# A change to a kernel

A Trainium2 kernel in raw Bass. Each change is traced through the code before it is run; then its result is given, and at the end why.

## The inputs

From the reference program:

~~~python
D_MODEL = 1024
BATCH = 1
SEQ = 256
DEPTH = 2
PLE_DIM = 256
HEAD_DIM = 128
MIX_WIDTH = D_MODEL
N_HEADS_A = MIX_WIDTH // (2 * HEAD_DIM)
A_QK_DIM = HEAD_DIM // 2
A_V_DIM = HEAD_DIM
N_HEADS_B = MIX_WIDTH // (2 * HEAD_DIM)
N_HEADS_C = MIX_WIDTH // HEAD_DIM
ROPE_THETA = 500000.0
ROPE_FRACTION = 4
QBLK = 128
DILATED_PATTERNS = ((128, 1), (512, 4), (2048, 16))
FORGET_BIAS_INIT = 2.0
RMS_EPS = 1e-6
N_EVEN = (DEPTH + 1) // 2
N_ODD = DEPTH // 2
A_QK_WIDTH = N_HEADS_A * 2 * A_QK_DIM
A_V_WIDTH = N_HEADS_A * A_V_DIM
B_WIDTH = N_HEADS_B * HEAD_DIM
EVEN_IN = 2 * A_QK_WIDTH + A_V_WIDTH + 3 * B_WIDTH + N_HEADS_B + MIX_WIDTH
ODD_IN = 4 * MIX_WIDTH
GRID_W = 64
CTX_LEN = 256
HEAD_DIM_2 = 64
A_HEADS = (D_MODEL // HEAD_DIM_2) // 2
A_KV_HEADS = 2
A_WIDTH = A_HEADS * HEAD_DIM_2
B_HEADS = (D_MODEL // HEAD_DIM_2) // 2
B_WIDTH_2 = B_HEADS * HEAD_DIM_2
DECAY_LORA = 64
ICLR_LORA = 64
GATE_LORA = 128
C_HEADS = D_MODEL // HEAD_DIM_2
C_KV_HEADS = 4
def setup_inputs(seed=0):
    out = dict(first_inputs(seed))
    for name, value in second_inputs(seed + 1).items():
        if name != "x":
            out[name + "_2"] = value
    return out
def setup_inputs(seed=0):
    import zlib
    import numpy as np
    out = dict(_drawn_inputs(seed))
    spreads = {}
    factors = {'norm_g': 4.308,
     'b_forget': 64.0,
     'qn_a': 8.0,
     'kn_a': 8.0,
     'qn_b': 8.0,
     'kn_b': 8.0,
     'lam_q1': 8.0,
     'lam_q2': 2.767,
     'subln_g': 8.0,
     'qn_c': 8.0,
     'kn_c': 8.0,
     'b_mod_2': 11.476,
     'q_gain_2': 64.0,
     'k_gain_2': 64.0,
     'rwkv_w2_2': 5.659,
     'rwkv_a0_2': 3.381,
     'rwkv_a2_2': 2.744,
     'rwkv_k_k_2': 64.0,
     'rwkv_k_a_2': 59.576,
     'rwkv_gn_w_2': 64.0,
     'rwkv_gn_b_2': 64.0,
     'sink_2': 177.449,
     'ctx_2': 5.187,
     'c_ctx_2': 5.608,
     'ffn_in_2': 4.73,
     'ffn_out_2': 4.756,
     'rwkv_r_k_2': 8.0,
     'odd_w_in_2': 8.0,
     'odd_w_out_2': 8.0}
    for name, (base, spread) in spreads.items():
        noise = np.random.default_rng([zlib.crc32(name.encode()), seed]).standard_normal(out[name].shape)
        drawn = base * np.exp(spread * noise) if base else spread * noise
        out[name] = __import__('jax').numpy.asarray(drawn.astype(out[name].dtype))
    for name, factor in factors.items():
        out[name] = (out[name] * factor).astype(out[name].dtype)
    return out
~~~

## The kernel

This version passes the check below. Parts that the changes do not touch are left out, as marked.

~~~python
from contextlib import ExitStack
import numpy as np
import concourse.bass as bass
from concourse import mybir
ALU = mybir.AluOpType
ACT = mybir.ActivationFunctionType
F32 = mybir.dt.float32
F32R = mybir.dt.float32r
I32 = mybir.dt.int32
AX_X = mybir.AxisListType.X
P = 128
D = 1024
KC = D // P
SEQ = 256
CTX = 256
TOK = SEQ + CTX
COLS = 256
TILE = KC * COLS
RING = 3
BANKS = 8
# ... lines 21 to 26 stand in the diff
D_FF = 2816
FFC = D_FF // P
C = 64
# ... lines 30 to 206 left out
        for what, later in (("rope", 12), ("stat", 10), ("root", 11), ("square", 9)):
# ... lines 208 to 244 left out
        for what, later in places:
# ... lines 246 to 253 left out
        self.flat, self.tok, self.gain, self.dim, self.scale, self.rope = flat, tok, gain, dim, scale, rope
# ... lines 255 to 266 left out
        for kind, tile, m, _ in mixer_halves(layer):
# ... lines 268 to 326 left out
        before = self.seen.get(name, 0)
        self.seen[name] = before + more
        return before
def build(nc, ins, out):
    order = weight_order()
    with ExitStack() as ctx:
# ... lines 333 to 335 left out
        def sem(name):
            if name not in sems:
                sems[name] = ctx.enter_context(nc.semaphore(name))
            return sems[name]
# ... lines 340 to 344 left out
        with ExitStack() as own:
            hn = sb("hn", [P, KC, TOK], F32, own)
# ... lines 347 to 349 left out
        mod_rows = sb("mod_rows", [P, 2, D])
# ... lines 351 to 356 left out
        rstd2 = sb("rstd2", [P, 2, TOK])
        rstd = rstd2[:, 0, :]
        tmp = sb("tmp", [P, TOK])
        sq2 = sb("sq2", [P, 2, TOK])
        rs2 = sb("rs2", [P, 2, TOK])
# ... lines 362 to 370 left out
        def param(name, k=0, n=1):
            a, _ = par_at[name]
            return par[:, a + k:a + k + n]
        ident, ones, blk = const("ident"), const("ones"), const("blk")
# ... lines 375 to 390 left out
        with ExitStack() as stack:
            common = phase("mix", {"const": f(two_n), "small": f(s2_n), "o": f(KC, TOK)}, stack)
            ph3 = phase("rec", {"r": f(4, TOK), "k": f(4, TOK), "v": f(4, TOK), "lora": f(3, TOK), "temps": f(8, TOK),
                                "own": f(4, 2 * TOK), "more": f(8, TOK), "bt1": f(4, TOK),
                                "vt": f(4, 512), "total": f(2, 2, 4, 4)})
            ph2 = phase("mix_in", {"before": f(15, TOK), "x_hi": parts_of_x, "x_lo": parts_of_x, "w_hi": parts_of_w, "w_lo": parts_of_w,
# ... lines 397 to 411 left out
        parts_out = out_halves(order)
# ... lines 413 to 420 left out
        def mixed_half(layer):
            return lambda n: (mixed[layer]["w_hi"][:, n % SPLITS], mixed[layer]["w_lo"][:, n % SPLITS])
# ... lines 423 to 426 left out
        y_sum = hn[:, 4:8, :]
        def pick(tensor, at, name):
# ... lines 429 to 434 left out
        def c2(name):
            return pick(ph2["const"], two_at, name)
# ... lines 437 to 471 left out
        after_in = order.index(("w_out_2e", 0, 0))
        free_slots = [ring[(after_in + k) % RING][:] for k in range(3)]
        kk = ph2["o"][:, 4:8, :]
        half_cols = [slice(0, SEQ), slice(SEQ, TOK)]
        def quarter(flat, n):
            return flat[:, n * 4 * SEQ:(n + 1) * 4 * SEQ].rearrange("p (m t) -> p m t", t=SEQ)
        def whole(tile):
            return quarter(tile.rearrange("p a b -> p (a b)"), 0)
        c_flat = c_silu[:].rearrange("p a b -> p (a b)")
        inc1, exc1 = quarter(c_flat, 0), quarter(c_flat, 1)
        inc1_chunks, exc1_chunks = (c_flat[:, k * 4 * SEQ:(k + 1) * 4 * SEQ].rearrange("p (n t) -> p n t", t=C) for k in range(2))
# ... lines 483 to 514 stand in the diff
        ROPE = {"a": (c1("perm_a"), ph1["rope"][:, 0, :], ph1["rope"][:, 1, :]),
                "c": (c1("perm_c"), ph1["rope"][:, 2, :], ph1["rope"][:, 3, :]),
                "pair": (c2("perm_pair"), c2("cos2"), c2("sin2")),
                "pair_w": (c4("perm_pair"), c4("cos2"), c4("sin2"))}
        def mask_of(table, t, parts, k0, k1):
            return table.rearrange("p (t n k) -> p t n k", t=2, n=2)[:, t, 0:parts, k0:k1]
        def units_of(kind):
# ... lines 522 to 533 left out
            elif kind == "fox":
                for g in range(2):
                    for t in range(2):
                        cols, keys = slice(t * P, (t + 1) * P), (t + 1) * P
                        sc, outs = [], []
                        for n, h in enumerate((2 * g, 2 * g + 1)):
                            sel = c1("sel").rearrange("p (h n) -> p h n", h=4)[0:4, h, :]
                            more = [(ph1["cum"][0:4, 1, cols], sel[:, 0:keys]), (sel[:, 0:P], ph1["cum"][0:4, 2, 0:keys])]
# ... lines 542 to 630 left out
        def readout(hf):
            for what in ("centre", "square", "root"):
                for g in range(2):
                    yield (what, hf, g)
            for g in range(2):
                yield ("normed", hf, g)
                yield ("affine", hf, g)
            for g in range(2):
                yield ("gate", hf, g)
        def recurrence_order():
            sums, products = decays(0)
            rates = [("rates", w, d, 0, g) for w in ("w2", "a2") for d in range(2) for g in range(2)]
            late = [("vt", 2), ("vt", 3), ("bonus", 1), ("vt", 0), ("vt", 1), *rates, ("bonus_in", 0), *sums[0], ("bonus", 0),
                    *sums[1][0:2], ("steps", 0, 0), ("exps", 0, 0), *sums[1][2:], *products[0][0:2], ("steps", 1, 0), ("exps", 1, 0),
# ... lines 645 to 657 stand in the diff
            return by_head(4 * (h % 2) + h // 2)
        def by_pair(h):
            return by_head(h // 2)
        eye8 = c2("eye64").unsqueeze(1).broadcast_to([P, 8, C])
# ... lines 662 to 667 left out
        def _(sp):
            for k in range(4):
                sp.dma_start(x[:, 2 * k:2 * k + 2, 0:SEQ], ins["x"][:, 2 * k:2 * k + 2, 0:SEQ]).then_inc(sem(f"x_in{k}"), 16)
                if k == 0:
                    sp.dma_start(base[:], ins["base"]).then_inc(sem("base_in"), 16)
            sp.dma_start(par[:], ins["params"]).then_inc(sem("params_in"), 16)
            for n in range(len(order)):
                if n == 1:
                    sp.dma_start(c_silu[:], ins["c"]).then_inc(sem("c_in"), 16)
                if n == RING:
# ... lines 678 to 684 stand in the diff
        def _(pool):
            pool.wait_ge(sem("x_in3"), 16)
            for n in range(2 * 2 * MOD_TILES):
# ... lines 688 to 691 left out
                pool.dma_start(mod_rows[:, n % 2, :], ins["mod_stream"][n]).then_inc(sem(f"mod_rows_in{n % 2}"), 16)
        @block.tensor
        def _(pe):
            turns, tally = Turns(), Tally()
            tile_no = [0]
# ... lines 697 to 702 left out
            def take_bank():
                b, use = turns.next()
                if use:
                    pe.wait_ge(bank_free[b], use)
                return psum[b], bank_full[b]
# ... lines 708 to 718 left out
            def release_tile(product=None):
                done_tiles[0] += 1
                last_product[0] = turns.n - 1 if product is None else product
            def first(mm):
                if done_tiles[0]:
                    mm.then_inc(sem("tile_used"), done_tiles[0])
                    done_tiles[0] = 0
# ... lines 726 to 754 left out
            def wait_normed(kc):
                pe.wait_ge(sem("normed"), tally.seen.get("normed", 0) - KC + kc + 1)
# ... lines 757 to 759 left out
            def project(name, layer, tok):
                o = ph4["o"] if layer else ph2["o"]
                for c in range(KC):
# ... lines 763 to 765 left out
                    bank, full = take_bank()
# ... lines 767 to 770 left out
                    for kc in range(KC):
# ... lines 772 to 775 left out
                        if kc == 0:
                            first(mm)
                    mm.then_inc(full, 1)
# ... lines 779 to 809 stand in the diff
                rows = by_head(d)
                bank, full = take_bank()
                pe.wait_ge(sem("lora_ready"), 1)
                for k in range(2):
                    m = 2 * g + k
                    mm = pe.matmul(bank[:, k * SEQ:(k + 1) * SEQ], s2(w)[rows, m * P:(m + 1) * P],
                                   ph3["lora"][rows, int(w == "a2"), half_cols[hf]], start=True, stop=True)
                mm.then_inc(full, 1)
            def blend(layer):
                halves, units = parts_of[layer], blend_units(layer)
                b_w = tally("w_split", len(halves))
                steps = blend_steps(layer)
                norms, scores = head_norms(steps), attention_pairs(units)
                b_r = tally("heads_roped", sum(st.rope is not None for st in steps))
# ... lines 824 to 827 left out
                def k_and_values():
                    (bank, full), (v_bank, v_full) = take_bank(), take_bank()
                    keep_busy(bank)
                    pe.wait_ge(sem("w_split"), b_w + 1)
                    tile_no[0] = halves[0].tile + 1
                    w = ring[halves[0].tile % RING]
                    high, low = mixed_half(layer)(0)
                    held["v"] = (turns.n - 1) % BANKS, (turns.n - 1) // BANKS
                    for kc in range(KC):
                        wait_normed(kc)
                        hi, lo = mixed[layer]["x_hi"][:, kc, :], mixed[layer]["x_lo"][:, kc, :]
# ... lines 839 to 850 left out
                def dense(n):
                    h = halves[n]
                    pe.wait_ge(sem("w_split"), b_w + n + 1)
# ... lines 854 to 858 left out
                    high, low = mixed_half(layer)(n)
                    for kc in range(KC):
                        wait_normed(kc)
                        hi, lo = mixed[layer]["x_hi"][:, kc, :], mixed[layer]["x_lo"][:, kc, :]
# ... lines 863 to 866 left out
                        if kc == 0 and n > 0:
                            mm.then_inc(sem("w_used"), 1)
# ... lines 869 to 915 left out
            def head_norms(steps):
                b_sq = tally("qk_squares", sum(st.gain is not None for st in steps))
                b_n = tally("qk_normed", sum(st.rope is not None and st.gain is not None for st in steps))
                def step(what, i):
# ... lines 920 to 931 left out
            def attention(us):
                n = len(us)
                b_p, b_t = tally("p_ready", n), tally("pT_ready", n)
                def step(i):
# ... lines 936 to 1111 left out
            def ffn(layer, which, tok):
                halves = halves_of[2 * layer + which]
                b_h, b_w = tally("hidden", FFC), tally("w_split", len(halves))
# ... lines 1115 to 1119 left out
                for kc in range(KC):
                    wait_normed(kc)
                    hi, lo = ph5["x_hi"][:, kc, 0:tok], ph5["x_lo"][:, kc, 0:tok]
                    for n, (bank, full) in enumerate(taken):
                        if kc == 0:
                            pe.wait_ge(sem("w_split"), b_w + n + 1)
# ... lines 1126 to 1133 left out
                        if n and kc == KC - 1:
                            mm.then_inc(sem("w_used"), 1)
# ... lines 1136 to 1138 left out
                for n, h in enumerate(halves):
                    if n < 2:
                        continue
                    pe.wait_ge(sem("w_split"), b_w + n + 1)
# ... lines 1143 to 1158 left out
                    for kc in range(h.nk):
# ... lines 1160 to 1163 left out
                        if h.kind == "out":
                            hi, lo, last = ph5["h_hi"][:, k, 0:tok], ph5["h_lo"][:, k, 0:tok], k == FFC - 1
                            if h.c == 0:
                                pe.wait_ge(sem("hidden"), b_h + k + 1)
                        else:
                            hi, lo, last = ph5["x_hi"][:, kc, 0:tok], ph5["x_lo"][:, kc, 0:tok], kc == KC - 1
# ... lines 1170 to 1173 left out
                        if kc == 0 and n > 0:
                            mm.then_inc(sem("w_used"), 1)
# ... lines 1176 to 1179 left out
            def recurrence():
                def two(t):
                    return t.rearrange("p (k t) -> p k t", k=2)
                def tokens_of_v(t):
                    bank, full = take_bank()
                    for m in range(4):
                        mm = pe.transpose(bank[:, m * P:(m + 1) * P], ph3["v"][:, m, t * P:(t + 1) * P], ident)
                    mm.then_inc(full, 1)
                def bonus(hf):
                    for g in range(2):
                        bank, full = take_bank()
                        pe.wait_ge(sem("bonus_in"), 2 - hf)
                        pe.matmul(two(bank[:, :]), blk, bonus_of[hf][:, 2 * g:2 * g + 2, :], start=True, stop=True).then_inc(full, 1)
                def read(what, hf, g):
                    n, pick = 2 * (1 - hf) + g, (slice(None), slice(2 * g, 2 * g + 2), half_cols[hf])
                    bank, full = take_bank()
                    if what == "centre":
                        pe.wait_ge(sem("y_ready"), 2 - hf)
                        pe.matmul(two(bank[:, :]), blk, y_sum[pick], start=True, stop=True).then_inc(full, 1)
                    elif what == "square":
                        pe.wait_ge(sem("y_squares"), n + 1)
                        pe.matmul(two(bank[:, :]), blk, homes[0]["lw"][hf][:, 2 * g:2 * g + 2, :], start=True, stop=True).then_inc(full, 1)
                    else:
                        for k in range(2):
                            m = 2 * g + k
                            mm = pe.matmul(bank[:, k * SEQ:(k + 1) * SEQ], s2("g2")[:, m * P:(m + 1) * P],
                                           ph3["lora"][:, 2, half_cols[hf]], start=True, stop=True)
                        mm.then_inc(full, 1)
# ... lines 1208 to 1211 left out
                def product_of(kind, i, d, lvl, bank):
                    way, mt = scan[d], scan[d]["mt"][i % 2]
                    if kind == "inner":
                        return bank, way["b"], way["m"], d, lambda t: t
                    if kind == "inverse":
                        return bank, mt, way["t1"], d, lambda t: blocks(t, lvl, d)
                    return bank, way["t1"], mt, 0, lambda t: blocks(t, lvl, 1 - d)
# ... lines 1219 to 1222 left out
                def step(what, i, *more):
# ... lines 1224 to 1233 left out
                    if what == "inner":
# ... lines 1235 to 1243 left out
                        own = product_of("inner", i, d, lvl, bank)
# ... lines 1245 to 1254 left out
                    if what == "outer":
# ... lines 1256 to 1258 left out
                        own = product_of("transposed", i, d, lvl, bank)
# ... lines 1260 to 1264 left out
                    if what == "products":
                        k, nth = more
                        if k == 0:
                            near, pair, far = (take_bank() for _ in range(3))
                            for g in range(4):
                                for c in range(2):
                                    rows = [by_head(nth ^ d) for d in range(2)]
                                    bt, kt = ([at_pair(d, name, pairs[d])[rows[d], g, by_head(c)] for d in range(2)] for name in ("bt", "kt"))
# ... lines 1273 to 1282 left out
                        for n in range((2, 2, 1)[k]):
                            for g in range(4):
                                for c in range(2):
                                    for d in range(2):
                                        bt, kt, lw, rt = (at_pair(d, name, pairs[d]) for name in ("bt", "kt", "lw", "rt"))
# ... lines 1288 to 1300 left out
                    state, xs, us = ([scan[d][name] for d in range(2)] for name in ("state", "x", "u"))
                    kt, rt = ([at_pair(d, name, pairs[d])[:, :, at[d]] for d in range(2)] for name in ("kt", "rt"))
                    for d in range(2):
# ... lines 1304 to 1310 left out
                        elif what == "state":
                            pe.wait_ge(sem(f"chunk_u{d}"), n + 1)
                            pe.wait_ge(sem(f"tok_ready{d}"), i + 1)
# ... lines 1314 to 1353 left out
                    else:
                        for h in range(8):
                            hr = by_head(h % 2)
                            for d in range(2):
# ... lines 1358 to 1363 stand in the diff
                                r = at[d]
                                pe.matmul(bank[d][hr, by_pair(h)], vt[r, pairs[d], by_head(h)], rkt[d][r, by_parity(h)],
                                          start=False, stop=False, skip_group_check=True)
# ... lines 1367 to 1372 left out
                for what, *how in recurrence_order():
                    if what == "scan":
                        step(*how)
# ... lines 1376 to 1379 left out
                    elif what == "bonus":
                        bonus(*how)
                    elif what in ("centre", "square", "gate"):
# ... lines 1383 to 1388 stand in the diff
            schedule(dict(
                start=start, norm=norm_and_count, blend=blend, project=project, project_parts=project_parts, mixer=mixer, leave=leave,
                barrier=barrier, ffn=ffn, recurrence=recurrence, store=store))
        @block.scalar
        def _(act):
            turns, tally = Turns(), Tally()
# ... lines 1395 to 1416 left out
            def project(name, layer, tok):
                for c in range(KC):
                    if c == 4:
                        sums.append(turns.next())
                    if c == KC - 2:
                        exp_and_ln()
# ... lines 1423 to 1439 stand in the diff
                        other_table()
                        act.wait_ge(sem("c_in"), 32)
                        nc.scalar.activation(c_silu[:], c_silu[:], ACT.Silu).then_inc(sem("c_silu_ready"), 1)
# ... lines 1443 to 1451 left out
            def rates(w, d, hf, g):
                other_table()
                bank, free = full_bank()
                to, bias = (sig, "w0") if w == "w2" else (rate, "a0")
# ... lines 1456 to 1474 left out
            def blend(layer):
                halves, units = parts_of[layer], blend_units(layer)
                used = tally("w_used", len(halves) - 1)
                norms, scores = head_norms(blend_steps(layer)), attention_pairs(units)
                def dense(n):
                    h = halves[n]
                    if h.kind == "shift":
                        bank, _ = full_bank()
                        shifted[h.c] = (turns.n - 1) % BANKS, (turns.n - 1) // BANKS
                        act.wait_ge(sem("keep_ready"), 1)
                        nc.scalar.activation(rec_chunks[h.c], bank[:, :], ACT.Copy, scale=keep[:, h.c:h.c + 1]).then_inc(sem("kept"), 1)
# ... lines 1486 to 1490 left out
                    else:
                        nc.scalar.activation(ph2[h.kind][:, h.c, :], bank[:, :], ACT.Copy).then_inc(free, 1)
                        wait_read(free)
                def values():
                    for half in range(2 if layer else 1):
                        bank, free = full_bank()
                        v = ph4["v"][:, 2 * half:2 * half + 2, :] if layer else ph2["v"][:, :, :]
                        nc.scalar.activation(v.rearrange("p t c -> p (t c)"), bank[:, :], ACT.Copy).then_inc(free, 1)
# ... lines 1499 to 1502 left out
                def lora():
# ... lines 1504 to 1506 left out
                    nc.scalar.activation(ph3["lora"][:, 0, :], ph3["lora"][:, 0, :], ACT.Tanh).then_inc(sem("lora_ready"), 1)
# ... lines 1508 to 1565 left out
            def split_high(halves, n, used, place=split_half, private=EARLY):
                h = halves[n]
                act.wait_ge(slot_loaded[h.tile % RING], 16 * (h.tile // RING + 1))
                if n >= SPLITS + private:
                    act.wait_ge(sem("w_used"), used + n - SPLITS + 1)
                nc.scalar.activation(place(n)[0][:, 0:h.nk, :], raw_half(h), ACT.Copy).then_inc(sem("w_hi_ready"), 1)
# ... lines 1572 to 1575 left out
                    act.wait_ge(sem("w_used"), used + n - LAST_SPLITS + 1)
# ... lines 1577 to 1739 left out
            def leave(layer):
                b_u, b_x = tally("gate_used", KC), tally("x_embedded", KC)
                for c in range(KC):
                    bank, free = full_bank()
                    nc.scalar.activation(hn[:, c, 0:SEQ], bank[:, 0:SEQ], ACT.Copy).then_inc(free, 1)
# ... lines 1745 to 1747 left out
                def embedded(c):
# ... lines 1749 to 1754 left out
                    nc.scalar.activation(squares[c % 4][:, 0:SEQ], hn[:, c, 0:SEQ], ACT.Square).then_inc(sem("squares"), 1)
# ... lines 1756 to 1769 left out
            def ffn(layer, which, tok):
# ... lines 1771 to 1773 left out
                act.wait_ge(sem("normed"), tally.seen["normed"])
# ... lines 1775 to 1779 left out
                for n, h in enumerate(halves):
# ... lines 1781 to 1790 left out
                    elif h.kind == "up":
                        turns.next()
                        act.wait_ge(sem("product_ready"), b_p + h.c + 1)
                        nc.scalar.activation(ph5["h_hi"][:, h.c, 0:tok], ffn_hidden[:, h.c % 2, 0:tok],
                                             ACT.Copy).then_inc(sem("hidden_hi"), 1)
# ... lines 1796 to 1806 left out
            def fetch_two():
                act.dma_start(ph2["const"][:], ins["two"]).then_inc(sem("two_in"), 16)
                act.dma_start(ph2["small"][:], ins["small_two"]).then_inc(sem("two_in"), 16)
            def fetch_window():
                act.dma_start(ph4["const"][:], ins["win"]).then_inc(sem("window_in"), 16)
            def recurrence():
                def tokens_of_v(t):
                    bank, free = full_bank()
                    nc.scalar.activation(ph3["vt"][:, t, :], bank[:, :], ACT.Copy).then_inc(free, 1)
                    wait_read(free)
                    act.nop().then_inc(sem("vt_ready"), 1)
                def read(what, hf, g):
                    n, pick = 2 * (1 - hf) + g, (slice(None), slice(2 * g, 2 * g + 2), half_cols[hf])
                    if what == "square":
                        turns.next()
                        act.wait_ge(sem("centred"), n + 1)
                        nc.scalar.activation(homes[0]["lw"][hf][:, 2 * g:2 * g + 2, :], y_sum[pick], ACT.Square).then_inc(sem("y_squares"), 1)
                    elif what == "root":
                        exp_and_ln()
                        root(root_r[g], root_v[g])
                    elif what == "affine":
                        act.wait_ge(sem("y_scaled"), n + 1)
                        for m in (2 * g, 2 * g + 1):
                            y = y_sum[:, m, half_cols[hf]]
# ... lines 1831 to 1834 left out
                def step(d, what, i, *more):
                    halves, way = wkv_halves(d), scan[d]
                    if what == "tokens":
                        if i >= 2:
                            act.wait_ge(sem(f"state_ready{d}"), 1 + 2 * (i - 1))
                        for dst in (way["ktok"][i % 2], way["btok"][i % 2]):
                            bank, free = full_bank()
                            nc.scalar.activation(dst, bank[:, :], ACT.Copy).then_inc(free, 1)
                            wait_read(free)
                        act.nop().then_inc(sem(f"tok_ready{d}"), 1)
                    elif what == "products" and more[0] == 0:
# ... lines 1846 to 1850 left out
                        if d == 0:
                            nc.scalar.activation(way["nt"][:, cols], bank[:, 0:256], ACT.Copy).then_inc(sem("nt_ready0"), 1)
                        else:
                            pair = bank[:, :].rearrange("p (n t) -> p n t", n=2)
                            nc.scalar.activation(ph3["temps"][:, 0:2, cols], pair, ACT.Copy).then_inc(free, 1)
# ... lines 1856 to 1858 left out
                    elif what == "inner":
# ... lines 1860 to 1865 left out
                        nc.scalar.activation(way["t1"], bank[:, :], ACT.Copy).then_inc(sem(f"inner_ready{d}"), 1)
                        act.wait_ge(sem(f"inner_ready{d}"), (LEVELS - 1) * i + lvl)
                        act.nop().then_inc(free, 1)
                    elif what == "x":
# ... lines 1870 to 1872 left out
                        nc.scalar.activation(way["x"][r, :], bank[r, :], ACT.Copy).then_inc(sem(f"chunk_x{d}"), 1)
                        act.wait_ge(sem(f"chunk_x{d}"), n + 1)
                        act.nop().then_inc(free, 1)
                    elif what == "u":
# ... lines 1877 to 1879 left out
                        nc.scalar.activation(way["u"][r, :], bank[r, :], ACT.Copy, scale=-1.0).then_inc(sem(f"chunk_u{d}"), 1)
                        act.wait_ge(sem(f"chunk_u{d}"), n + 1)
# ... lines 1882 to 1887 left out
                for what, *how in recurrence_order():
                    if what == "scan":
                        for d in range(2):
                            step(d, *how)
# ... lines 1892 to 1896 left out
                        exps(*how)
                    elif what == "vt":
                        tokens_of_v(*how)
# ... lines 1900 to 1905 stand in the diff
                        read(what, *how)
            def store():
                act.wait_ge(sem("normed"), tally.seen.get("normed", 0))
                act.dma_start(out, hn[:, :, 0:SEQ]).then_inc(sem("stored"), 16)
                act.wait_ge(sem("stored"), 16)
            def norm_counted(kind, which, tok, summed=None):
                tally("normed", KC)
# ... lines 1913 to 1918 left out
        def _(dve):
            turns, tally, side = Turns(), Tally(), Modulation()
# ... lines 1921 to 1988 left out
            def split_low(halves, n, place=split_half):
                h = halves[n]
                if n == 0:
                    split_base[0] = tally("w_hi_ready", len(halves))
                dve.wait_ge(sem("w_hi_ready"), split_base[0] + n + 1)
                high, low = place(n)
                V.tensor_tensor(low[:, 0:h.nk, :], raw_half(h), high[:, 0:h.nk, :].bitcast(F32),
                                ALU.subtract).then_inc(sem("w_split"), 1)
            def split_low_last(halves, n):
# ... lines 1998 to 2001 left out
                high, low = last_half(n)
                V.tensor_tensor(low[:, 0:h.nk // 2], raw_last(h), high[:, 0:h.nk // 2].bitcast(F32),
                                ALU.subtract).then_inc(sem("w_split"), 1)
            def norm(kind, which, tok, summed=None):
# ... lines 2006 to 2015 left out
                def low_part(kc):
                    dve.wait_ge(sem("x_hi_ready"), b_hi + kc + 1)
                    to = ph5 if kind == "split" else mixed[which[0]]
                    V.tensor_tensor(to["x_lo"][:, kc, 0:tok], hn[:, kc, 0:tok], to["x_hi"][:, kc, 0:tok].bitcast(F32),
                                    ALU.subtract).then_inc(sem("normed"), 1)
                for kc in range(KC):
                    if kind in ("split", "mixed"):
                        V.tensor_tensor(hn[:, kc, 0:tok], x[:, kc, 0:tok], rstd[:, 0:tok], ALU.mult).then_inc(sem("x_scaled"), 1)
# ... lines 2024 to 2048 left out
            def project(name, layer, tok):
                for c in range(KC):
                    if c == 4:
# ... lines 2052 to 2064 stand in the diff
                        split_low(parts_out, c + 1, mixed_half(0))
                    if c == 4:
                        sums.append(turns.next())
                    bank, free = full_bank()
                    gated_add(bank, free, 0, 5, c, tok)
            def summed_logs(d, hf, n):
                inc, exc = (homes[0]["rt"][hf], homes[0]["kt"][hf]) if d == 0 else (inc1, exc1)
                if n < 4:
                    dve.wait_ge(sem("sigmoids"), 8 * (1 - hf) + 4 * d + n + 1)
                    link(V.tensor_tensor_scan(inc[:, n, :], c2("reset")[:, 0:SEQ], sig[d][hf][:, n, :], 0.0, ALU.mult, ALU.add))
                elif d == 0:
                    link(V.tensor_tensor(exc, inc, sig[0][hf], ALU.subtract))
                    dve.nop().then_inc(sem("logs0"), 1)
                elif n == 4:
                    total = ph3["total"][:, 1, hf].rearrange("p m c -> p (m c)")
# ... lines 2080 to 2084 left out
            def decay(d, hf, n):
                cols = half_cols[hf]
                r, k, norm_k = (t[:, :, cols] for t in (ph3["r"], ph3["k"], kk))
                a, bt, step = rate[d][hf], homes[d]["bt"][hf], step_of[d][hf]
# ... lines 2089 to 2105 left out
            def bonus_in(hf):
                cols = half_cols[hf]
                for m in range(4):
                    last = V.scalar_tensor_tensor(bonus_of[hf][:, m, :], ph3["r"][:, m, cols], param("r_k", m), ph3["k"][:, m, cols],
# ... lines 2110 to 2148 left out
            def gated_add(bank, free, layer, v, c, tok):
                parts = [(0, slice(0, SEQ)), (1, slice(SEQ, TOK))][:tok // SEQ]
                for k, cols in parts:
                    last = V.scalar_tensor_tensor(x[:, c, cols], bank[:, cols], modv[:, layer, v, c, k:k + 1],
# ... lines 2153 to 2158 left out
            def head_norms(steps):
                def chunks(st, t):
                    return t.rearrange("p (c t) -> p c t", t=st.tok)
                def step(what, i):
# ... lines 2163 to 2390 left out
            def recurrence():
                def two(t):
                    return t.rearrange("p (k t) -> p k t", k=2)
# ... lines 2394 to 2398 left out
                def read(what, hf, g):
                    pick = (slice(None), slice(2 * g, 2 * g + 2), half_cols[hf])
                    y = y_sum[pick]
                    if what == "centre":
# ... lines 2403 to 2405 left out
                        V.scalar_tensor_tensor(y, two(bank[:, :]), -1.0 / 64, y, ALU.mult, ALU.add).then_inc(free, 1)
# ... lines 2407 to 2414 left out
                    elif what == "gate":
# ... lines 2416 to 2418 left out
                        V.tensor_tensor(ph3["o"][:, 4 + 2 * g:6 + 2 * g, half_cols[hf]], y, two(bank[:, :]), ALU.mult).then_inc(free, 1)
# ... lines 2420 to 2433 left out
                def step(d, what, i, *more):
                    way, st = scan[d], scan[d]["state"]
                    nt, m, mt, b = way["nt"], way["m"], way["mt"][i % 2], way["b"]
# ... lines 2437 to 2439 left out
                    elif what == "products":
# ... lines 2441 to 2453 left out
                                V.tensor_tensor(eight(b), eight(way["nt_for_b"]), wkv_mask(d, 1), ALU.mult)
# ... lines 2455 to 2457 left out
                        else:
                            parts = (((way["kkt"], LEVELS + 1), (way["rkt"], LEVELS + 2)), ((way["rbt"], LEVELS + 2),))[k - 1]
                            for n, (dst, mask) in enumerate(parts):
                                last = V.tensor_tensor(four(dst[i % 2][:, cols]), four(bank[:, 256 * n:256 * n + 256]),
# ... lines 2462 to 2475 left out
                            V.tensor_tensor(eight(b), eight(way["nt_for_b"]), wkv_mask(d, lvl + 1), ALU.mult)
# ... lines 2477 to 2504 left out
                for what, *how in recurrence_order():
                    if what == "scan":
                        for d in range(2):
                            step(d, *how)
                    elif what in ("rates", "sums", "decay", "bonus_in"):
                        feature(what, *how)
                    elif what == "vt":
# ... lines 2512 to 2517 stand in the diff
                        read(what, *how)
            quiet = lambda *a, **k: None
# ... lines 2520 to 2610 left out
~~~

## The check

Each version is built for the chip and then run in the instruction-level simulator with its race detector on. The run must end, and the outputs must be finite and agree with the reference within bounds. A version can fail by a data race, a semaphore race, a deadlock, NaN or inf, wrong values, a read of memory that it has not written, or a refusal by the build. The simulator fills memory that was never written with NaN and refuses most reads of bytes that still belong to an earlier tile.

## Change 1, to the kernel above

~~~diff
--- before.py
+++ after.py
@@ -21,6 +21,7 @@
 SPLITS = 2
 LAST_SPLITS = 5
 EARLY = 3
+OUT_FIRST = 4
 WARM = 9
 PAIR_LAG = 2
 AHEAD = 3
@@ -483,32 +484,33 @@
         root_v, root_r = ([c_flat[:, 4 * SEQ * k + TOK * g:4 * SEQ * k + TOK * (g + 1)] for g in range(2)] for k in range(2))
         rate = [[quarter(free_slots[0], 1), whole(rs2[:, :, :])], [quarter(free_slots[1], 0), whole(ms2[:, :, :])]]
         own = [ph3["own"][:, k, :].rearrange("p (m t) -> p m t", t=SEQ) for k in range(4)]
-        homes = [{"rt": [own[0], quarter(mod_rows[:, 0, :], 0)], "kt": [own[1], quarter(mod_rows[:, 1, :], 0)],
-                  "lw": [own[2], whole(sq2[:, :, :])], "bt": [own[3], quarter(free_slots[0], 0)]},
+        homes = [{"rt": [own[2], quarter(mod_rows[:, 0, :], 0)], "kt": [own[3], quarter(mod_rows[:, 1, :], 0)],
+                  "lw": [own[0], whole(sq2[:, :, :])], "bt": [own[1], quarter(free_slots[0], 0)]},
                  {name: [t[:, :, cols] for cols in half_cols] for name, t in
                   (("rt", ph3["r"]), ("kt", kk), ("lw", ph3["k"]), ("bt", ph3["bt1"]))}]
-        sig = [[own[2], whole(rstd2[:, :, :])], [y_sum[:, :, 0:SEQ], whole(hn[:, 6:8, :])]]
+        sig = [[own[0], whole(rstd2[:, :, :])], [y_sum[:, :, 0:SEQ], whole(hn[:, 6:8, :])]]
         step_of = [homes[0]["lw"], sig[1]]
         bonus_of = [inc1, quarter(free_slots[0], 1)]
         def at_pair(d, name, pair):
             return homes[d][name][pair // 2][:, :, pair % 2 * P:(pair % 2 + 1) * P]
         two_of = lambda t: [t[:, 0, :], t[:, 1, :]]
-        idle = [tmp[:, :], *(ph3["temps"][:, k, :] for k in range(2, 8)), *(ph3["more"][:, k, :] for k in range(8)),
-                *(hn[:, k, :] for k in range(4)), c2("cos2"), c2("sin2"), *two_of(rs2), *two_of(rstd2),
-                *(free_slots[2][:, k * TOK:(k + 1) * TOK] for k in range(4)),
-                *(free_slots[1][:, k * TOK:(k + 1) * TOK] for k in range(2, 4))]
+        lasting = [*(hn[:, k, :] for k in range(4)), c2("cos2"), c2("sin2"), *two_of(rs2), *two_of(rstd2),
+                   *(free_slots[2][:, k * TOK:(k + 1) * TOK] for k in range(4)),
+                   *(free_slots[1][:, k * TOK:(k + 1) * TOK] for k in range(2, 4))]
+        passing = [tmp[:, :], *(ph3["temps"][:, k, :] for k in range(2, 8)), *(ph3["more"][:, k, :] for k in range(8)),
+                   *(lasting.pop() for _ in range(4))]
         rates_use = [s2("w2"), s2("a2"), ph3["lora"][:, 0, :], ph3["lora"][:, 1, :]]
         scan = [{}, {}]
-        scan[0]["nt"] = scan[0]["nt_for_b"] = idle.pop(0)
+        scan[0]["nt"] = scan[0]["nt_for_b"] = passing.pop(0)
         scan[1]["nt"], scan[1]["nt_for_b"] = ph3["temps"][:, 0, :], ph3["temps"][:, 1, :]
+        scan[0]["x"], scan[0]["u"] = lasting.pop(0), lasting.pop(0)
         scan[1]["x"], scan[1]["u"] = two_of(ms2)
         for way in scan:
-            for name in ("m", "b", "t1", "x", "u"):
-                if name not in way:
-                    way[name] = idle.pop(0)
-            way["state"] = idle.pop(0).rearrange("p (s g c) -> p s g c", s=2, g=4)
+            for name in ("m", "b", "t1"):
+                way[name] = passing.pop(0)
+            way["state"] = lasting.pop(0).rearrange("p (s g c) -> p s g c", s=2, g=4)
             for name in ("mt", "kkt", "rkt", "rbt", "ktok", "btok"):
-                way[name] = [idle.pop(0), rates_use.pop(0) if rates_use else idle.pop(0)]
+                way[name] = [passing.pop(0), rates_use.pop(0) if rates_use else lasting.pop(0)]
         SRC = {"hn": hn, "o2": ph2["o"]}
         rec_chunks = [ph3["r"][:, m, :] for m in range(4)] + [ph3["k"][:, m, :] for m in range(4)] + \
                      [ph3["v"][:, m, :] for m in range(4)] + [ph3["lora"][:, m, :] for m in range(3)]
@@ -645,13 +647,17 @@
                     *products[0][2:], *products[1]]
             out, before = list(readout(1)), len(late)
             for k, step in enumerate(wkv_order()):
-                yield ("scan", *step)
+                if step != ("state", 3, 1):
+                    yield ("scan", *step)
+                if step == ("u", 3, 1):
+                    yield ("gqa_parts",)
                 while late and k >= LATE_FROM + (before - len(late)) * LATE_OVER // before:
                     yield late.pop(0)
                 if OUT_FROM <= k < OUT_FROM + 2 * len(out) and (k - OUT_FROM) % 2 == 0:
                     yield out[(k - OUT_FROM) // 2]
             yield ("scan_done",)
             yield from readout(0)
+            yield ("begin_out",)
         def by_head(h):
             return slice(h * C, (h + 1) * C)
         def by_parity(h):
@@ -678,7 +684,10 @@
                     sp.dma_start(x[:, :, SEQ:TOK], ins["x"][:, :, SEQ:TOK]).then_inc(sem("ctx_in"), 16)
                 if n >= RING:
                     sp.wait_ge(sem("tile_used"), n - RING + 1)
-                if after_in <= n < after_in + 3:
+                if n == after_in:
+                    for d in range(2):
+                        sp.wait_ge(sem(f"tok_ready{d}"), 3)
+                elif after_in < n < after_in + 3:
                     sp.wait_ge(sem("scan_done"), 3)
                 sp.dma_start(ring[n % RING][:], ins["stream"][n]).then_inc(slot_loaded[n % RING], 16)
         @block.gpsimd
@@ -779,31 +788,42 @@
                     if m == 1:
                         release_tile(product)
                 sum_squares(KC - 1, tok)
+            begun_out = []
+            def begin_out(c):
+                if c == 0:
+                    out_base[:] = [tally("w_split", KC), tally("o_split", KC)]
+                h = parts_out[c]
+                pe.wait_ge(sem("w_split"), out_base[0] + c + 1)
+                tile_no[0] = h.tile + 1
+                if h.m == 1:
+                    release_tile()
+                return take_bank()
+            def out_part(bank, c, kc, tok):
+                high, low = mixed_half(0)(c)
+                if c == 0:
+                    pe.wait_ge(sem("o_split"), out_base[1] + kc + 1)
+                hi, lo = ph2["x_hi"][:, kc, 0:tok], ph2["x_lo"][:, kc, 0:tok]
+                mm = pe.matmul(bank[:, 0:tok], high[:, kc, :], hi, start=kc == 0, stop=False)
+                if kc == 0:
+                    first(mm)
+                mm = pe.matmul(bank[:, 0:tok], high[:, kc, :], lo, start=False, stop=False)
+                if kc == 0 and c > 0:
+                    mm.then_inc(sem("w_used"), 1)
+                return pe.matmul(bank[:, 0:tok], low[:, kc, :], hi, start=False, stop=kc == KC - 1)
+            out_base = []
             def project_parts(tok):
-                b_w, b_o = tally("w_split", KC), tally("o_split", KC)
                 for c, h in enumerate(parts_out):
-                    pe.wait_ge(sem("w_split"), b_w + c + 1)
-                    tile_no[0] = h.tile + 1
-                    if h.m == 1:
-                        release_tile()
-                    bank, full = take_bank()
-                    high, low = mixed_half(0)(c)
+                    if c == 0:
+                        bank, full = begun_out
+                    else:
+                        bank, full = begin_out(c)
                     if h.m == 1 and c > 1:
                         sum_squares(c - 3, tok)
                         sum_squares(c - 2, tok)
-                    for kc in range(KC):
+                    for kc in range(OUT_FIRST if c == 0 else 0, KC):
                         if c == KC - 1 and kc == KC - 2:
                             sum_squares(KC - 2, tok)
-                        if c == 0:
-                            pe.wait_ge(sem("o_split"), b_o + kc + 1)
-                        hi, lo = ph2["x_hi"][:, kc, 0:tok], ph2["x_lo"][:, kc, 0:tok]
-                        mm = pe.matmul(bank[:, 0:tok], high[:, kc, :], hi, start=kc == 0, stop=False)
-                        if kc == 0:
-                            first(mm)
-                        mm = pe.matmul(bank[:, 0:tok], high[:, kc, :], lo, start=False, stop=False)
-                        if kc == 0 and c > 0:
-                            mm.then_inc(sem("w_used"), 1)
-                        mm = pe.matmul(bank[:, 0:tok], low[:, kc, :], hi, start=False, stop=kc == KC - 1)
+                        mm = out_part(bank, c, kc, tok)
                     mm.then_inc(full, 1)
                 sum_squares(KC - 1, tok)
             def rates(w, d, hf, g):
@@ -1358,6 +1378,8 @@
                                 mm = pe.matmul(bank[d][hr, by_pair(h)], state[d][hr, old, h // 2, :], rt[d][hr, h // 2, :],
                                                start=h < 2, stop=False, skip_group_check=True)
                         in_turn(mm)
+                        for d in range(2):
+                            pe.wait_ge(sem(f"chunk_u{d}"), n + 1)
                         for h in range(8):
                             hr = by_head(h % 2)
                             for d in range(2):
@@ -1383,6 +1405,10 @@
                         read(what, *how)
                     elif what == "scan_done":
                         pe.drain().then_inc(sem("scan_done"), 1)
+                    elif what == "begin_out":
+                        begun_out[:] = begin_out(0)
+                        for kc in range(OUT_FIRST):
+                            out_part(begun_out[0], 0, kc, TOK)
             def store():
                 pass
             quiet = lambda *a, **k: None
@@ -1423,17 +1449,23 @@
                     b, use = turns.next()
                     act.wait_ge(bank_free[b], use + 1)
                     square(c, tok)
+            out_used = [0]
+            def out_high(kc, tok):
+                nc.scalar.activation(ph2["x_hi"][:, kc, 0:tok], ph2["o"][:, kc, 0:tok], ACT.Copy).then_inc(sem("o_hi_ready"), 1)
+            def gqa_parts():
+                for kc in range(OUT_FIRST):
+                    out_high(kc, TOK)
+                out_used[0] = tally("w_used", KC - 1)
+                split_high(parts_out, 0, out_used[0], mixed_half(0), 0)
             def project_parts(tok):
-                used = tally("w_used", KC - 1)
                 act.dma_start(c_silu[:], ins["c"]).then_inc(sem("c_in"), 16)
-                split_high(parts_out, 0, used, mixed_half(0), 0)
-                for kc in range(KC):
-                    nc.scalar.activation(ph2["x_hi"][:, kc, 0:tok], ph2["o"][:, kc, 0:tok], ACT.Copy).then_inc(sem("o_hi_ready"), 1)
-                split_high(parts_out, 1, used, mixed_half(0), 0)
+                for kc in range(OUT_FIRST, KC):
+                    out_high(kc, tok)
+                split_high(parts_out, 1, out_used[0], mixed_half(0), 0)
                 came = []
                 for c in range(KC):
                     if 2 <= c + 1 < KC:
-                        split_high(parts_out, c + 1, used, mixed_half(0), 0)
+                        split_high(parts_out, c + 1, out_used[0], mixed_half(0), 0)
                     if c == 4:
                         sums.append(turns.next())
                     if c == 5:
@@ -1900,6 +1932,8 @@
                     elif what == "bonus":
                         for g in range(2):
                             turns.next()
+                    elif what == "gqa_parts":
+                        gqa_parts()
                     elif what == "scan_done":
                         act.drain().then_inc(sem("scan_done"), 1)
                     elif what in ("centre", "square", "root", "affine", "gate"):
@@ -2052,13 +2086,17 @@
                         sums.append(turns.next())
                     bank, free = full_bank()
                     gated_add(bank, free, layer, 5, c, tok)
+            def out_low(kc, tok):
+                dve.wait_ge(sem("o_hi_ready"), kc + 1)
+                V.tensor_tensor(ph2["x_lo"][:, kc, 0:tok], ph2["o"][:, kc, 0:tok], ph2["x_hi"][:, kc, 0:tok].bitcast(F32),
+                                ALU.subtract).then_inc(sem("o_split"), 1)
+            def gqa_parts():
+                for kc in range(OUT_FIRST):
+                    out_low(kc, TOK)
+                split_low(parts_out, 0, mixed_half(0))
             def project_parts(tok):
-                b_o = tally("o_hi_ready", KC)
-                split_low(parts_out, 0, mixed_half(0))
-                for kc in range(KC):
-                    dve.wait_ge(sem("o_hi_ready"), b_o + kc + 1)
-                    V.tensor_tensor(ph2["x_lo"][:, kc, 0:tok], ph2["o"][:, kc, 0:tok], ph2["x_hi"][:, kc, 0:tok].bitcast(F32),
-                                    ALU.subtract).then_inc(sem("o_split"), 1)
+                for kc in range(OUT_FIRST, KC):
+                    out_low(kc, tok)
                 split_low(parts_out, 1, mixed_half(0))
                 for c in range(KC):
                     if 2 <= c + 1 < KC:
@@ -2512,6 +2550,8 @@
                         turns.next()
                     elif what == "bonus":
                         bonus(*how)
+                    elif what == "gqa_parts":
+                        gqa_parts()
                     elif what == "scan_done":
                         dve.drain().then_inc(sem("scan_done"), 1)
                     elif what in ("centre", "square", "normed", "gate"):
~~~

### Trace

1. Hunks in order.
   - `OUT_FIRST = 4`.
   - `homes[0]` permutes the four `own` blocks: half-0 `lw` moves to `own[0]`, `bt` to `own[1]`, `rt` to `own[2]` and `kt` to `own[3]`. `sig[0][0]` becomes `own[0]`.
   - `idle` is split into `lasting` and `passing`.
   - `recurrence_order` drops `("state", 3, 1)`, yields `gqa_parts` after `("u", 3, 1)`, and yields `begin_out` after `readout(0)`.
   - SP loads tile `after_in` on `tok_ready{d} >= 3` instead of `scan_done`.
   - PE: `begin_out`, `out_part`, a shorter `project_parts`, a `chunk_u` wait in the read step, and a `begin_out` branch.
   - ACT and DVE: chunks 0..3 of `x_hi` and `x_lo`, and half 0 of the w_out split, move into `gqa_parts`.

2. Pool counts. `passing` holds 1 + 6 + 8 + 4 = 19. Its uses are `nt` 1, then (3 + 6) for each way = 18, total 19. `lasting` holds 4 + 2 + 2 + 2 + 4 + 2 = 16, less 4 popped = 12. Its uses are x and u 2, states 2, and odd-side buffers 12 - 4 from `rates_use` = 8, total 12. No pop from an empty list.

3. Where each buffer lands. Way 0 takes m, b, t1, mt[0], kkt[0], rkt[0] from `temps` 2..7 and rbt[0], ktok[0], btok[0] from `more` 0..2. Way 1 takes m, b, t1, mt[0], kkt[0] from `more` 3..7, and its other even-side buffers from `free_slots`. The odd-side buffers, used by i = 3, are in `rates_use`, `hn`, `cos2`, `rs2`, `rstd2` and `free_slots[2]`. State, x and u are also lasting.

4. What `gqa_parts` overwrites. `ph2` is `before` f(15, TOK), then `x_hi`, `x_lo`, `w_hi`, `w_lo`. `ph3` is r, k, v, lora = 4 + 4 + 4 + 3 = 15 TOK, then `temps` 8 TOK, `own` 4·2·TOK = 8 TOK, `more` 8 TOK. `x_hi[:, kc, 0:tok]` runs over 8 chunks of 512. Read in declared order, `x_hi` lies on `temps`, `x_lo` on `own`, and `w_hi`/`w_lo` (two halves of 2 TOK each) on `more`. `phase` itself is left out, but the new split into `passing` (temps, more) and lasting fits only this layout. So x_hi 0..3 is temps 0..3, x_lo 0..3 is own[0] and own[1], and w half 0 is more 0..1 and more 4..5.

5. Does the final scan read step still need any of these? It reads `state`, `rt`, `vt`, `rkt`, u and `rbt`. Half-0 `rt` of d = 0 is now `own[2]`, which x_lo 0..3 misses. For i = 3, `rkt[1]` is lasting. ACT reaches `gqa_parts` after its u step, whose bank result follows earlier PE work; the skill page on TensorE gives program-order completion of matmuls. That hazard closes on the `own` permutation.

6. Dropped state step. It held `pe.wait_ge(sem(f"chunk_u{d}"), n + 1)`. The read step's second half consumes u, and the added loop `pe.wait_ge(sem(f"chunk_u{d}"), n + 1)` replaces that wait. All engines iterate the same generator, so bank turns stay matched. No printed line waits for the last state value.

7. Early load of tile `after_in` into `free_slots[0]`. Residents are quarter 0 = `homes[0]["bt"][1]`, and quarter 1 = `rate[0][0]` and `bonus_of[1]`. Half 1 goes first (`8 * (1 - hf)`), so i = 0, 1 use the half-1 bt and i = 2, 3 use `own[1]`. `tok_ready0 >= 3` means the i = 2 tokens, made from half-0 bt and lw, were copied; those came out of the decay that reads `rate[0][0]`. `bonus 1` precedes the rates in `late`. Whether products of i = 1 precede tokens of i = 2 rests on `wkv_order`, which is left out; the intended sequence is plausible. Tiles after_in + 1 and + 2 still wait for `scan_done`, protecting slots 1 and 2.

8. Semaphore and bank counts. DVE `o_split` rises to 4 in `gqa_parts`. PE needs `out_base[1] + 1..4` in `begin_out`, then 5..8 after the rest. ACT raises `o_hi_ready` in order 1..8 and DVE waits kc + 1. `w_split` for half 0 comes from `gqa_parts`, so c = 0 finds base + 1. PE takes the c = 0 bank after `readout(0)`, and ACT/DVE count it in `project_parts`, the same place in the turn sequence as printed. `begun_out[:]` receives (bank, full). `out_base` is bound before the call. No stall appears: `gqa_parts` does not depend on PE's `begin_out`.

9. Who touches x_lo between `gqa_parts` and `begin_out`? In between come the last read step, `scan_done`, and all of `readout(0)`. Its square branch on ACT is `nc.scalar.activation(homes[0]["lw"][hf][:, 2 * g:2 * g + 2, :], y_sum[pick], ACT.Square)`. With hf = 0 the destination is `homes[0]["lw"][0]`, now `own[0]`. Is that inside the early x_lo?

10. Addresses. `own[0]` is 4 × 256 = 1024 floats at the start of `ph3["own"]`. `x_lo` chunks 0 and 1 are 2 × 512 = 1024 floats at the same start. g = 0 writes own[0] m 0..1, 512 floats, all of x_lo chunk 0. g = 1 writes m 2..3, all of x_lo chunk 1. Before the change, `lw[0]` was own[2], and x_lo was filled only after the readout, so scratch use was harmless. Now x_lo is filled first and then overwritten.

11. Is it a race or an ordered overwrite? DVE issues `out_low` 0..3 in `gqa_parts`, then later its centre step. ACT waits `sem("centred") >= n + 1` before Square, so the square follows DVE's x_lo writes. PE waits `y_squares >= n + 1` in the square product, then reaches `begin_out`, where `out_part` reads `x_lo[:, 0]` and `[:, 1]`. Its `o_split` wait is already met and nothing rewrites chunks 0 and 1: `project_parts` on DVE starts at `range(OUT_FIRST, KC)`. All accesses are chained, so the detector has no unordered pair here. PE reads finite squares of centred y.

12. Size of the error. The second product for kc = 0 and 1 should add W·(o - hi), a rounding remainder. It now adds W·y² over 256 contraction rows to output chunk 0; the other chunks c = 1..7 read the same x_lo 0 and 1, so they are wrong too. The squares are taken before `root` and `normed`, so nothing makes them small. Input magnitudes are not printed, but squares in place of remainders are far outside rounding unless y is tiny. The result enters `x` through `gated_add` and reaches the output.

13. Other aliases. Readout's `root_r`/`root_v` lie in `c_flat`, whose DMA stays in `project_parts`. hf = 1 squares use `sq2`. `o` chunks 4..7 are written by gate, and their split stays after it. These close.

14. Weighing. The semaphore chain closes, and the early DMA in step 7 is only a possible race. The overwrite in steps 9 to 12 happens on every schedule and is fully ordered, given the declared layout. The forecast is finite wrong values, from squares of y lying where the low parts of attention chunks 0 and 1 should be.

Verdict before the run: it gives wrong values (chance of passing: 12 in 100).

### Result

The version read memory that it had not written, or went out of bounds.

~~~text
RuntimeError: Attempt to read data for sbuf tensor mix_in_x_lo (id: 59) accessed memory that's potentially conflicting with
  - rec_own (line 335, 
~~~

## Trying a fix

Steps 9 to 11 found it: `mix_in_x_lo` (id 59) is the early `x_lo`; `rec_own`, line 335 before the cut, is `own[0]` under the half-0 squares. The permutation set it off; scratch outside chunks 0..3 is needed, and `own[2]` is dead and held it before.

~~~diff
--- before.py
+++ after.py
@@ -492,4 +492,5 @@
         step_of = [homes[0]["lw"], sig[1]]
         bonus_of = [inc1, quarter(free_slots[0], 1)]
+        square_home = [homes[0]["rt"][0], homes[0]["lw"][1]]
         def at_pair(d, name, pair):
             return homes[d][name][pair // 2][:, :, pair % 2 * P:(pair % 2 + 1) * P]
@@ -1219,5 +1220,5 @@
                     elif what == "square":
                         pe.wait_ge(sem("y_squares"), n + 1)
-                        pe.matmul(two(bank[:, :]), blk, homes[0]["lw"][hf][:, 2 * g:2 * g + 2, :], start=True, stop=True).then_inc(full, 1)
+                        pe.matmul(two(bank[:, :]), blk, square_home[hf][:, 2 * g:2 * g + 2, :], start=True, stop=True).then_inc(full, 1)
                     else:
                         for k in range(2):
@@ -1853,5 +1854,5 @@
                         turns.next()
                         act.wait_ge(sem("centred"), n + 1)
-                        nc.scalar.activation(homes[0]["lw"][hf][:, 2 * g:2 * g + 2, :], y_sum[pick], ACT.Square).then_inc(sem("y_squares"), 1)
+                        nc.scalar.activation(square_home[hf][:, 2 * g:2 * g + 2, :], y_sum[pick], ACT.Square).then_inc(sem("y_squares"), 1)
                     elif what == "root":
                         exp_and_ln()
~~~

Half-0 squares return to `own[2]`, under `x_lo` chunks 4 and 5, which are filled only in `project_parts`, as in the passing kernel. The last read of half-0 `rt` there precedes the centre product, and `centred` orders the squares after it. Half 1 keeps `sq2`, and no count or space changes. The remaining risk is a second fault hidden behind the first, likeliest in the early load of tile `after_in` or in the left-out scan order. A pass is likelier than not. Chance of passing: 80 in 100.

The patched version passed the check.

The run confirms that moving the half-0 squares to `own[2]` clears the refused read and that no second fault shows; the patched version was not run on a chip. The patch cures the fault: the early low parts now reach `out_part` intact. It adds no wait and gives up no part of the change. The two uses of `square_home` belong together, and neither was run alone. The message names `rec_own` and not the block or the write; that the half-0 squares are the write follows from the patch, which moves nothing else. That `own[2]` lies under chunks 4 and 5 is read from the declared order, since `phase` is left out, and the lines that raise `centred` are left out too.

## Why change 1 failed

The rule comes from the check: most reads through one tensor's name are refused while their bytes were last written under another's. Order between the accesses does not lift that. Before the change the order of filling protected these lines: all of `x_lo` was written in `project_parts`, after the readout's last use of its scratch.

By the code a chip would be harmed: PE would read squares where remainders belong. The size of that error was not run.

The trace in hindsight. Steps 9 to 11 reached the real cause. The false step is the verdict in 14, prepared by the line in step 11 that "PE reads finite squares of centred y". It assumed that an ordered overwrite would run through to the comparison with the reference.

The check says the simulator "refuses most reads of bytes that still belong to an earlier tile". `ph3["own"]` and `ph2["x_lo"]` are separate tensors, made by separate `phase` calls. A write through one followed by a read through the other, with no new write under the second name, is here stopped at the read. Step 12's estimate of the error bears on a chip, not on what this check meets first.

Step 7 left the early load of tile `after_in` open. The patched version keeps those lines and passes, so that load did not fail the check.

To carry over. When a change fills a buffer earlier and it shares bytes with scratch under another name, list every scratch write between the new fill and its last read. In this simulator such an overwrite fails at most reads as another tensor's data, even when all accesses are ordered.
